# A change to a kernel

A Trainium2 kernel in raw Bass. Each change is traced through the code before it is run; then its result is given, and at the end why.

## The inputs

From the reference program:

~~~python
D_MODEL = 1024
BATCH = 1
SEQ = 256
DEPTH = 2
HEAD_DIM = 64
ATTN_WIDTH = D_MODEL // 2
N_Q_HEADS = ATTN_WIDTH // HEAD_DIM
N_KV_HEADS = 2
GQA_GROUP = N_Q_HEADS // N_KV_HEADS
KV_WIDTH = N_KV_HEADS * HEAD_DIM
WINDOW = 128
BLOCK = 128
N_BUCKETS = 32
MAX_DISTANCE = 128
SSM_GROUP_CH = 16
SSM_WIDTH = D_MODEL // 2
SSM_GROUPS = SSM_WIDTH // SSM_GROUP_CH
SSM_STATE = 64
DT_MIN = 1e-3
DT_MAX = 1e-1
N_BRANCHES = 2
IN_COLS = ATTN_WIDTH + 2 * KV_WIDTH + SSM_WIDTH + N_BRANCHES * D_MODEL
D_FF = 2816
N_EXPERTS = 8
TOP_K = 2
D_FF_EXPERT = 3584
N_DENSE = (DEPTH + 1) // 2
N_MOE = DEPTH // 2
PLE_DIM = 256
DEEPNORM_ALPHA = (2 * DEPTH) ** 0.25
DEEPNORM_BETA = (8 * DEPTH) ** -0.25
LN_EPS = 1e-5
NEG_INF = -1e30
kernel_name = "hybrid_swa_s5_moe_deepnorm"
~~~

The reference program's inputs, by name, type and shape:

~~~text
x: float32 [1, 256, 1024]
p: float32 [2, 1, 256, 256]
rel_bias: float32 [32, 8]
w_in: float32 [2, 1024, 3328]
attn_sinks: float32 [2, 8]
ssm_lambda_re: float32 [2, 32, 64]
ssm_lambda_im: float32 [2, 32, 64]
ssm_log_dt: float32 [2, 32]
ssm_b_re: float32 [2, 32, 64, 16]
ssm_b_im: float32 [2, 32, 64, 16]
ssm_c_re: float32 [2, 32, 16, 64]
ssm_c_im: float32 [2, 32, 16, 64]
ssm_d: float32 [2, 512]
w_glu: float32 [2, 512, 512]
b_glu: float32 [2, 512]
w_branch_attn: float32 [2, 512, 1024]
w_branch_ssm: float32 [2, 512, 1024]
w_out: float32 [2, 1024, 1024]
ln1_g: float32 [2, 1024]
ln1_b: float32 [2, 1024]
ffn_w_gate_up: float32 [1, 1024, 5632]
ffn_w_down: float32 [1, 2816, 1024]
moe_router: float32 [1, 1024, 8]
moe_w_gate_up: float32 [1, 8, 1024, 7168]
moe_w_down: float32 [1, 8, 3584, 1024]
ple_w_proj: float32 [2, 256, 1024]
ple_w_gate: float32 [2, 1024, 1024]
ln2_g: float32 [2, 1024]
ln2_b: float32 [2, 1024]
~~~

## The kernel

This version passes the check below. Parts that the changes do not touch are left out, as marked.

~~~python
from contextlib import ExitStack
import numpy as np
import concourse.bass as bass
from concourse import mybir
F32 = mybir.dt.float32
F32R = mybir.dt.float32r
I32 = mybir.dt.int32
U32 = mybir.dt.uint32
ALU = mybir.AluOpType
ACT = mybir.ActivationFunctionType
AX = mybir.AxisListType.X
P = 128
D = 1024
SEQ = 256
# ... lines 15 to 20 left out
SG, SCH, SST = 32, 16, 64
CL = 4
NC = SEQ // CL
ST = SG * SST // P
DFF, DFE, NE, PLE = 2816, 3584, 8, 256
# ... lines 26 to 73 left out
def program(nc, x, xT_in, pT_in, relb, hot_in, const_in, sinks, lre_in, lim_in, ldt_in, bc_in,
# ... lines 75 to 77 left out
    with ctx:
        BASE, END = 16512, 229344
        top = [0]
        def place(name, shape, dt=F32, at=None):
            n = int(np.prod(shape[1:]))
            if at is None:
# ... lines 84 to 87 left out
        def sem(name):
            return ctx.enter_context(nc.semaphore(name))
# ... lines 90 to 105 left out
        npass = place("npass", [1, 8], I32)
# ... lines 107 to 163 left out
        at = [0]
        def cut(n, *dims, reset=None):
            if reset is not None:
# ... lines 167 to 184 left out
        local_at = at[0]
        local = cut(ST * 32, ST)
        prod_at = at[0]
        assert prod_at == PROD_AT
        prod = cut(4 * 512, 4)
        vw = cut(4 * 512, 4)
        assert at[0] == CPOW_AT
        cpow = cut(2 * ST * CL * 32, 2).rearrange("p r (a t c) -> p r a t c", a=ST, t=CL)
        assert at[0] == SHIFTED_AT
        shifted = cut(ST * SEQ, ST)
        assert at[0] == TURNS_AT
        turns = cut(2 * ST * NC, 2, ST)
        assert at[0] == RAW_AT
        raw = cut(4 * ST * SCH, 4, ST)
        assert at[0] <= ARENA // 8 * 8
        bpow = cut(2 * ST * P, 2, reset=prod_at).rearrange("p r (a k c) -> p r a k c", a=ST, k=CL)
        c0 = (cut(2 * ST * 32, 2, ST, reset=pr_at), xb[:, 1, :].rearrange("p (r a c) -> p r a c", r=2, a=ST))
        yT = cut(4 * SEQ, 4, reset=gin_at + 8 * SEQ)
        ltmp = local.rearrange("p a c -> p (a c)")
        uT = xb[:, 0, :].rearrange("p (c n) -> p c n", c=4)
        xs = (xb[:, 1, :].rearrange("p (r n) -> p r n", r=2), vw[:, 0:2, :])
        ga, sT = (prod[:, 2 * i:2 * i + 2, :].rearrange("p a (t n) -> p (a t) n", t=2) for i in range(2))
        mtmp = vw.rearrange("p a b -> p (a b)")[:, 0:6 * SEQ].rearrange("p (b c n) -> p b c n", b=2, c=3)
        rows = cut(HEADS * BIAS_W, HEADS, reset=0)
        relb_sb = cut(HEADS * P, HEADS)
        assert at[0] <= 16 * SEQ and BIAS_W <= ST * 32
        hot_sb = cut(BIAS_W, reset=local_at)
        def sm(i, n=32, j=0):
            return small[:, i, j:j + n]
        (LRE, LIM, LDT, DT, RR, TH, K1, K2, SN, SH, CS, NR, NI, DEN, CRE, CIM) = range(16)
        PWR, PWI = 16, 24
        LAR, LAI, RHO, R2 = 40, 44, SH, K2
        sm_d, sm_hb = sm(32, 8), sm(33, 8)
        sink = sm(34, 16)
        half_neg = sm(35, 1, 16)
        norm_stat = [small[:, b, 0:12].rearrange("p (a b) -> p a b", a=2) for b in range(NB)]
        norm_mv, norm_veps, norm_rstd = ([sm(b, n, j) for b in range(NB)] for n, j in ((2, 12), (1, 14), (1, 15)))
        mx, esk, den, neg_mx = (sm(37, 8, 8 * i) for i in range(4))
        lgt = small[:, 38, 0:16].rearrange("p (a b) -> p a b", a=2)
        top = small[:, 38, 16:32].rearrange("p (a b) -> p a b", a=2)
        selm = small[:, 39, 0:16].rearrange("p (a b) -> p a b", a=2)
        oh = small[:, 33, 8:24].rearrange("p (a b) -> p a b", a=2)
        topf = small[:, 32, 8:24].rearrange("p (a b) -> p a b", a=2)
        gts = sm(35, 6, 20)
        cnt = sm(36, 2, 12)
        slot_gate = sm(36, 1, 28)
        psum = ctx.enter_context(nc.psum_tensor("psum", [P, 8, 512], F32))
        bank = [psum[:, i, :] for i in range(8)]
        def halves(b):
            return bank[b][:, :].rearrange("p (a b) -> p a b", a=2)
        OUT_BANKS = (2, 3, 5, 6)
        MAP_BANKS = ((4, 5, 6, 7), (0, 1, 4, 7))
        HIDDEN_BANKS = ((0, 1), (4, 7))
        GATHER_BANKS = (4, 7, 1, 0)
        landed = [sem(f"unit_landed{i}") for i in range(RING)]
        unit_used = sem("unit_used")
        xI_hi, xI_lo, x_turned = sem("layer_input_hi_ready"), sem("layer_input_lo_ready"), sem("layer_input_turned")
        ga_hi, ga_lo, s_hi, s_lo = sem("gelu_hi_ready"), sem("gelu_lo_ready"), sem("s_hi_ready"), sem("s_lo_ready")
        a_lo, m_hi, m_lo, v_ready = sem("a_lo_ready"), sem("merged_hi_ready"), sem("merged_lo_ready"), sem("values_by_channel_ready")
        hi_ready, lo_ready = sem("unit_hi_ready"), sem("unit_lo_ready")
        xT_hi, xT_lo, pT_hi, pT_lo = sem("xT_hi_ready"), sem("xT_lo_ready"), sem("pT_hi_ready"), sem("pT_lo_ready")
        rt_hi, rt_lo = sem("router_hi_ready"), sem("router_lo_ready")
# ... lines 247 to 252 stand in the diff
        bias_ps, bias_row, bias_out = sem("bias_row_ready"), sem("bias_row_copied"), sem("bias_row_stored")
        pt_dma, ln_dma, rt_dma, out_dma = sem("ple_input_landed"), sem("ln_landed"), sem("router_landed"), sem("out_stored")
        dve_step, pool_step, final_step = sem("vector_step"), sem("pool_step"), sem("vector_final_step")
        exp_in, exp_out = sem("prep_for_scalar"), sem("prep_from_scalar")
        turns_used = sem("turns_used")
        params_ready, turns_ready, raw_dma, zeroed = sem("params_ready"), sem("turns_ready"), sem("state_maps_landed"), sem("zeroed")
        bpow_ready, cpow_ready = sem("input_powers_ready"), sem("output_powers_ready")
        gin_full, gin_ready = sem("input_maps_turned"), sem("input_maps_ready")
        local_full, local_ready, shifted_ready = sem("local_maps_full"), sem("local_maps_ready"), [sem("shifted_by_scalar"), sem("shifted_by_pool")]
        g_full = sem("gemm_group_full")
        g_free = [sem("gemm_bank0_free"), sem("gemm_bank1_free")]
        u_ready, bu_full, bu_free = sem("u_ready"), sem("bu_full"), sem("bu_free")
        xs_ready, y_full = sem("states_ready"), sem("y_full")
        gelu_in, gelu_th, gelu_ready = sem("gelu_arg_ready"), sem("gelu_tanh_ready"), sem("gelu_ready")
        glu_th, s_ready = sem("glu_tanh_ready"), sem("s_ready")
        qk_ready = sem("qkv_ready")
        sc_full, sc_read = sem("scores_full"), sem("scores_read")
        soft_in, soft_exp, probs = sem("logits_ready"), sem("exp_ready"), sem("probs_ready")
        pt_full, pt_ready, av_full, a_ready = sem("probsT_full"), sem("probsT_ready"), sem("av_full"), sem("a_ready")
        m_ready, o_full, var_ready, rstd_ready = sem("merged_ready"), sem("out_full"), sem("var_ready"), sem("rstd_ready")
        ln_ready, xT_ready, ln_used = sem("ln_ready"), sem("xT_ready"), sem("ln_used")
        rl_copied = sem("router_logits_copied")
        t_full, pp_read = sem("normed_turned"), sem("ple_proj_read")
        pg_th, res_ready = sem("ple_tanh_ready"), sem("residual_ready")
        h_th, h_ready = sem("hidden_tanh_ready"), sem("hidden_ready")
        routed = sem("router_banks_read")
        r_full, sel_ready, pos_full, pass_ready = sem("router_full"), sem("selection_ready"), sem("positions_full"), sem("passes_ready")
        pickw_ready = sem("weighted_pick_ready")
        pick_ready, x_free = sem("pick_ready"), [sem("slot_bank5_free"), sem("slot_bank6_free")]
        x_full, xg_ready, hT_ready, spread_ready = sem("slot_group_full"), sem("gathered_ready"), sem("hiddenT_ready"), sem("spread_ready")
        left_full = sem("expert_out_left_half_full")
        rows_done = sem("rows_of_all_experts_done")
        spread_full, outer_added = sem("spread_out_full"), sem("expert_out_added")
        xb_hi, xb_parted, first_hi, first_lo, staged = sem("normed_hi_ready"), sem("normed_in_two_parts"), sem("first_rows_hi_ready"), sem("first_rows_lo_ready"), sem("gathered_staged")
        ye_hi, ye_lo, gate_read = sem("expert_out_hi_ready"), sem("expert_out_lo_ready"), sem("expert_gate_read")
        block = ctx.enter_context(nc.Block())
        def of_layer(u):
            return (0, u) if u < LAYER_UNITS else (1, u - LAYER_UNITS)
        def ring_slot(u):
            i = of_layer(u)[1]
            return i % MIXER_RING if i < MIXER_UNITS else RING_ORDER[(i - MIXER_UNITS) % RING]
        landing, lands = {}, [0] * RING
        for u in range(MOE_BASE + NE * EXPERT_UNITS):
            lands[ring_slot(u)] += 1
            landing[u] = lands[ring_slot(u)]
        last_in = {ring_slot(u): u for u in range(LAYER_UNITS)}
        def arrived(eng, u, laps=0):
            eng.wait_ge(landed[ring_slot(u)], 16 * landing[u] + laps * 16)
        CHUNKS = ESTEPS // 2 + 1
        def units_of(kind, j):
            return 2 if kind == "d" or j == CHUNKS - 1 else 4
        def numbered(seq, base):
            at = {}
            for x in seq:
                at[x] = base
                base += units_of(*x)
            return at, base
        FIRST = (("g", 0), ("u", 0))
        STEPS = (("g", 1), ("d", 0), ("u", 1), ("d", 1), ("g", 2), ("d", 2), ("u", 2), ("d", 3), ("g", 3), ("d", 4), ("u", 3), ("d", 5))
        AHEAD = (("g", 0), ("d", ESTEPS - 1), ("u", 0))
        order_first, EXPERT_BASE = numbered(FIRST, MOE_BASE)
        order, AHEAD_BASE = numbered(STEPS, EXPERT_BASE)
# ... lines 315 to 334 left out
        def split_used(eng, u, laps=0):
# ... lines 336 to 352 left out
                return hi_place[HI_PLACE[l][i]], ringr[:, ring_slot(u), :]
            if u < MOE_BASE:
                return wh[:, u % SPLIT, :], wl[:, u % SPLIT, :] if l else ringr[:, ring_slot(u), :]
            n = buffer_at[(u - EXPERT_BASE) % EXPERT_UNITS]
            return wh_spare[:] if n == SPLIT else wh[:, n, :], wl[:, n, :]
        def hi_free(eng, u, laps):
            l, i = of_layer(u)
            if u >= MOE_BASE:
                if buffer_user[u] is not None:
                    split_used(eng, buffer_user[u], laps * RING)
                return
            if i >= MIXER_UNITS:
                if i >= MIXER_UNITS + SPLIT:
                    split_used(eng, u - SPLIT, laps * RING)
                return
            where = HI_PLACE[l][i]
            before = [j for j in HI_PLACE[l] if j < i and HI_PLACE[l][j] == where]
            if before:
                split_used(eng, l * LAYER_UNITS + max(before))
            elif where == "late":
                eng.wait_ge(y_full, 2 * l + 2)
            elif where == "turns":
                eng.wait_ge(xs_ready, 2 * l + 2)
            elif l and where == "norm":
                split_used(eng, LAYER_UNITS + 13)
            elif l:
                split_used(eng, last_in[int(where[4:])] if where != "early" else LAYER_UNITS - 1)
        def make_hi(eng, u, laps=0):
            arrived(eng, u, laps)
            hi_free(eng, u, laps)
            eng.activation(parts(u)[0], ring[:, ring_slot(u), :], ACT.Copy).then_inc(hi_ready, 1)
        def make_lo(eng, u, laps=0):
            eng.wait_ge(hi_ready, split_index(u) + 1 + laps * RING)
            hi, lo = parts(u)
            eng.tensor_tensor(lo, ring[:, ring_slot(u), :], hi.bitcast(F32), ALU.subtract).then_inc(lo_ready, 1)
        def group_full(eng, l, g):
            if g in UNIT_OF_GROUP:
                split_used(eng, l * LAYER_UNITS + UNIT_OF_GROUP[g])
            else:
                eng.wait_ge(g_full, 8 * l + PLACE_IN_FULL[g])
        class Chain:
            def __init__(self, eng, s):
                self.eng, self.sem, self.n, self.base = eng, s, 0, 0
            def link(self, ins):
                ins.then_inc(self.sem, 1)
                self.n += 1
                self.eng.wait_ge(self.sem, self.base + self.n)
        def make_turns(eng, link, temps, l):
            co, si = turns[:, 0], turns[:, 1]
            eng.memset(co[:, :, 0:1], 1.0)
            link(eng.memset(si[:, :, 0:1], 0.0))
            for j in range(6):
                k = 1 << j
                n = min(ST, 256 // k)
                for a in range(0, ST, n):
                    s0 = l * ST + a
                    wr = small[:, PWR + 2 + j, s0:s0 + n].unsqueeze(2).to_broadcast([P, n, k])
                    wi = small[:, PWI + 2 + j, s0:s0 + n].unsqueeze(2).to_broadcast([P, n, k])
                    t1, t2 = (t[:, 0:n * k].rearrange("p (a b) -> p a b", a=n) for t in temps)
                    c_in, c_out, s_in, s_out = co[:, a:a + n, 0:k], co[:, a:a + n, k:2 * k], si[:, a:a + n, 0:k], si[:, a:a + n, k:2 * k]
                    eng.tensor_tensor(c_out, c_in, wr, ALU.mult)
                    eng.tensor_tensor(t1, s_in, wi, ALU.mult)
                    eng.tensor_tensor(s_out, s_in, wr, ALU.mult)
# ... lines 416 to 421 stand in the diff
            return (small[:, r:r + k, l * ST + a:l * ST + a + n].rearrange("p k a -> p a k").unsqueeze(3).to_broadcast(wide)
                    for r in (LAR, LAI))
        def input_powers(eng, link, l, temps, n):
            for rows_, cols_ in halves_of:
                for ri in range(2):
                    link(eng.tensor_copy(bpow[rows_, ri, :, 0, cols_], raw[rows_, ri]))
            k = CL - 1
            for a in range(0, ST, n):
                lr, li = powers(l, a, n, k)
                br, bi = (raw[:, i, a:a + n].unsqueeze(2).to_broadcast([P, n, k, SCH]) for i in range(2))
                t1, t2 = (t[:, 0:n * k * SCH].rearrange("p (a k c) -> p a k c", a=n, k=k) for t in temps)
                for ri, (f1, f2, op) in enumerate(((lr, li, ALU.subtract), (li, lr, ALU.add))):
                    eng.tensor_tensor(t1, br, f1, ALU.mult)
                    link(eng.tensor_tensor(t2, bi, f2, ALU.mult))
                    for rows_, cols_ in halves_of:
                        link(eng.tensor_tensor(bpow[rows_, ri, a:a + n, 1:, cols_], t1[rows_], t2[rows_], op))
            eng.nop().then_inc(bpow_ready, 1)
        def output_maps(eng, link, l, temps):
            wide = [P, ST, SCH]
            kr, ki = (small[:, r, l * ST:(l + 1) * ST].unsqueeze(2).to_broadcast(wide) for r in (CRE, CIM))
            t = [v[:, 0:ST * SCH].rearrange("p (a c) -> p a c", a=ST) for v in temps]
            eng.tensor_tensor(t[0], raw[:, 2], kr, ALU.mult)
            eng.tensor_tensor(t[1], raw[:, 3], ki, ALU.mult)
            eng.tensor_tensor(t[2], raw[:, 2], ki, ALU.mult)
            link(eng.tensor_tensor(t[3], raw[:, 3], kr, ALU.mult))
            eng.tensor_tensor(raw[:, 0], t[0], t[1], ALU.subtract)
            link(eng.tensor_tensor(t[2], t[2], t[3], ALU.add))
            link(eng.tensor_scalar(raw[:, 1], t[2], -1.0, None, ALU.mult))
            for rows_, cols_ in halves_of:
                for ri in range(2):
                    link(eng.tensor_copy(c0[l][rows_, ri, :, cols_], raw[rows_, ri]))
            eng.nop().then_inc(cpow_ready, 1)
        def output_powers(eng, link, l, temps, n, starts):
            for a in starts:
                lr, li = powers(l, a, n, CL)
                cr, ci = (raw[:, i, a:a + n].unsqueeze(2).to_broadcast([P, n, CL, SCH]) for i in range(2))
                t1, t2 = (t[:, 0:n * CL * SCH].rearrange("p (a k c) -> p a k c", a=n, k=CL) for t in temps)
                for ri, (f1, f2, op) in enumerate(((li, lr, ALU.add), (lr, li, ALU.subtract))):
                    eng.tensor_tensor(t1, ci, f1, ALU.mult)
                    link(eng.tensor_tensor(t2, cr, f2, ALU.mult))
                    for rows_, cols_ in halves_of:
                        link(eng.tensor_tensor(cpow[rows_, ri, a:a + n, :, cols_], t1[rows_], t2[rows_], op))
            if a + n == ST:
                eng.nop().then_inc(cpow_ready, 1)
        def shift_inputs(copy, g, quarters, done):
            src = uT.rearrange("p c (m t) -> p c m t", t=CL)
            dst = shifted.rearrange("p (c q) (m t) -> p c q m t", q=4, t=CL)
            for q in quarters:
                for k in range(CL):
                    ins = copy(dst[32 * k:32 * k + 32, 2 * g:2 * g + 2, q, :, k:CL], src[32 * q:32 * q + 32, 2 * g:2 * g + 2, :, 0:CL - k])
            ins.then_inc(done, 1)
        def dense_units(l):
            def cols(w, c, n=256):
                return w.rearrange("(k p) n -> p k n", p=P)[:, :, c:c + n]
            def krows(w, k, n=2):
                return w.rearrange("(k p) n -> p k n", p=P)[:, k:k + n, :]
            wi = w_in[l]
            yield from (cols(wi, c) for c in (768, 1024, 0, 256, 512))
            yield from (cols(wi, c) for c in range(1280, 3072, 256))
            yield cols(w_glu[l], 0, 512)
            yield cols(wi, 3072)
            yield from (cols(w, c, 512) for c in (0, 512) for w in (w_ba[l], w_bs[l]))
            yield from (krows(w_out[l], k) for k in range(0, KD, 2))
# ... lines 485 to 487 left out
        def _(sp):
            for row, src in ((LDT, ldt_in), (LIM, lim_in), (LRE, lre_in)):
# ... lines 490 to 508 left out
            def small_loads():
                sp.dma_start(raw.rearrange("p a b c -> p (a b c)"), bc_in[0]).then_inc(raw_dma, 16)
                sp.dma_start(cst[:], const_in[:, :]).then_inc(const_dma, 16)
                for dst, src in ((sm_d, d_in), (sm_hb, bglu_in), (sink, sinks)):
                    sp.dma_start(dst, src).then_inc(prep_in, 16)
# ... lines 514 to 584 left out
            for n, (b, part) in enumerate(((0, slice(0, D)), (1, slice(0, D // 2)), (1, slice(D // 2, D)))):
                sp.wait_ge(ln_ready, 3 * NB + n + 1)
                sp.dma_start(out.rearrange("(b p) d -> p b d", p=P)[:, b, part], xa[:, b, part]).then_inc(out_dma, 16)
            sp.wait_ge(out_dma, 16 * 3)
        @block.tensor
        def _(pe):
# ... lines 591 to 594 left out
            def product(dst, ah, al, u, rows, k, c, n, first, last):
                bh, bl = weights(u, rows, k, c, n)
                pe.matmul(dst, ah, bh, start=first, stop=False, skip_group_check=True)
                pe.matmul(dst, ah, bl, start=False, stop=False, skip_group_check=True)
                return pe.matmul(dst, al, bh, start=False, stop=last, skip_group_check=True)
            def product_by_column(dst, bh, bl, u, rows, k, c, first, last):
                ah, al = weights(u, rows, k, c, P)
                pe.matmul(dst, ah, bh, start=first, stop=False, skip_group_check=True)
                pe.matmul(dst, ah, bl, start=False, stop=False, skip_group_check=True)
                return pe.matmul(dst, al, bh, start=False, stop=last, skip_group_check=True)
# ... lines 605 to 646 left out
            def gather_rows(ps, q):
                for d in range(2):
                    dc = 2 * q + d
                    for b in range(NB):
                        for part in (xbh, xbl):
                            mm = pe.matmul(ps[:, d * 2 * P:(d + 1) * 2 * P], part[:, b, dc * P:(dc + 1) * P], pick[:, b, :],
                                           start=(b == 0 and part is xbh), stop=(b == NB - 1 and part is xbl))
# ... lines 654 to 656 left out
            for l in range(DEPTH):
# ... lines 658 to 662 left out
                def project(kind):
# ... lines 664 to 671 left out
                    for t in range(2):
                        dst = b[:, t * SEQ:(t + 1) * SEQ]
                        if u == 0 and t:
                            arrived(pe, u)
                        for k in range(KD):
                            if u == 0 and t == 0 and k == KD // 2:
                                pe.wait_ge(xT_rest, 16)
                            if l:
                                mm = product_by_column(dst, xTh[:, k, :], xIl[:, k, :], u, KD, k, t * P, k == 0, k == KD - 1)
                            else:
                                mm = pe.matmul(dst, w[:, k, t * P:(t + 1) * P], xT[:, k, :], start=(k == 0), stop=(k == KD - 1))
# ... lines 683 to 725 left out
                def scores(r):
# ... lines 727 to 731 left out
                    for j, h in enumerate(hs):
                        q = HD * (h % 2)
                        if n == 0:
                            dst = bank[5 + j % 2][:, (j // 2) * P:(j // 2 + 1) * P]
                        else:
                            dst = halves(5 + j % 2)[:, j // 2, :]
                        mm = pe.matmul(dst, qT[q:q + HD, h // 2, n * P:(n + 1) * P], kT[q:q + HD, h // 4, 0:(n + 1) * P],
# ... lines 739 to 835 left out
                def by_token_halves(u, n, banks, hi, lo, before={}, first_block=None):
                    for i in range(n):
                        pe.wait_ge(lo_ready, split_index(u + i) + 1)
                        for m in range(2):
                            if before.get((i, m)) is not None:
                                before[i, m]()
                            for j in range(4):
                                k, o = (m, j) if i or first_block is None else (j % 2, 2 * m + j // 2)
# ... lines 844 to 860 left out
                def turn(src, b):
                    pe.wait_ge(ln_ready, b + 1 + (NB if src is xa else 2 * NB * l))
                    for q in range(2):
# ... lines 864 to 866 left out
                        mm.then_inc(x_turned if src is xa else t_full, 1)
# ... lines 868 to 876 left out
                if l == 1:
                    def router_logits():
                        pe.wait_ge(rt_lo, 1)
                        pe.wait_ge(pp_read, 3)
                        dst = bank[0][0:NE, 0:SEQ]
                        for k in range(KD):
                            pe.matmul(dst, rth[:, k, :], xTh[:, k, :], start=(k == 0), stop=False)
                            pe.matmul(dst, rtl[:, k, :], xTh[:, k, :], start=False, stop=False)
                            mm = pe.matmul(dst, rth[:, k, :], xTl[:, k, :], start=False, stop=(k == KD - 1))
# ... lines 886 to 908 left out
                if l == 0:
                    def up(s, lap, par, free):
                        if free is not None:
# ... lines 912 to 959 left out
            def project(c, o, u, it, mid=None):
                n, w = units_of("g", c), 1 if c == CHUNKS - 1 else 2
                rows_ = KD // n
                for i in range(n):
                    if i == n // 2 and mid is not None:
# ... lines 965 to 972 left out
            def gate(c, u, it, done, mid=None):
                if done is not None:
                    pe.wait_ge(gate_read, done)
                project(c, 0, u, it, mid)
            def up(c, u, it, done, mid=None):
                if done is not None:
# ... lines 979 to 986 left out
            def down(i, u, it, mid=None):
# ... lines 988 to 990 left out
                for kk in range(2):
                    if kk and mid is not None:
# ... lines 993 to 1024 left out
            def ending(e, p, last=False):
# ... lines 1026 to 1039 left out
                def scatter(ps, b, o):
                    part = slice(o * 512, (o + 1) * 512)
                    pe.matmul(ps, spread[:, b, :], yeh[:, part], start=True, stop=False)
                    return pe.matmul(ps, spread[:, b, :], yel[:, part], start=False, stop=True)
# ... lines 1044 to 1064 left out
        def _(act):
# ... lines 1066 to 1073 left out
            def copy_maps(l):
                for n in range(8):
                    act.wait_ge(gin_full, 8 * l + n + 1)
                    dst = gin[:, 2 * n:2 * n + 2].rearrange("p a r n -> p (a r n)")
                    act.activation(dst, bank[MAP_BANKS[l][n % 4]][:, :], ACT.Copy).then_inc(gin_ready, 1)
# ... lines 1079 to 1081 left out
            for l in range(DEPTH):
# ... lines 1083 to 1094 left out
                def exp_probs(r):
# ... lines 1096 to 1099 left out
                    for j in range(w):
                        part = lg8[:, j, :] if n == 0 else lg[:, j, :]
                        ins = act.activation(part, part, ACT.Exp, bias=neg_mx[:, j:j + 1], accum_out=den[:, j:j + 1])
# ... lines 1103 to 1291 left out
            def some_hi(kind, c, n0, n1, it, where=None):
                u = (order if where is None else where)[(kind, c)]
# ... lines 1294 to 1313 left out
                hidden_tanh(2, it, order[("g", 2)], lap)
                some_hi("u", 2, 0, 4, it), hidden_hi(3, 7, e, p), some_hi("d", 3, 0, 2, it)
                some_hi("g", 3, 0, 2, it), some_hi("d", 4, 0, 1, it), hidden_hi(4, 8, e, p), some_hi("d", 4, 1, 2, it)
                hidden_tanh(3, it, order[("g", 3)], lap)
                some_hi("u", 3, 0, 2, it), some_hi("d", 5, 0, 1, it), hidden_hi(5, 9, e, p), some_hi("d", 5, 1, 2, it)
                make_hi(act, AHEAD_BASE, it * (EXPERT_UNITS // RING))
            def ending(e, p, second, last=False):
                lap = e * EXPERT_UNITS
                if last:
                    hidden_hi(ESTEPS - 1, 0, e, p)
                    some_hi("d", ESTEPS - 1, 1, 2, e, order_last)
                    ends = order_last
                else:
                    rows_hi(e, p, second)
                    some_hi("g", 0, 1, 4, e, order_ahead), hidden_hi(ESTEPS - 1, 0, e, p)
                    some_hi("d", ESTEPS - 1, 0, 2, e, order_ahead)
                    hidden_tanh(0, e + 1, order_ahead[("g", 0)], lap)
                    some_hi("u", 0, 0, 2, e, order_ahead)
                    ends = order_ahead
                for o in range(2):
                    if o == 0:
                        act.wait_ge(left_full, e + 1)
                    else:
                        split_used(act, ends[("d", ESTEPS - 1)] + 1, lap)
                    act.activation(yeh[:, o * 512:(o + 1) * 512], bank[2 + o][:, :], ACT.Copy, scale=slot_gate).then_inc(ye_hi, 1)
                if not last:
                    some_hi("u", 0, 2, 4, e, order_ahead), some_hi("g", 1, 0, 2, e + 1)
            some_hi("u", 0, 0, 2, 0, order_first)
            hidden_tanh(0, 0, order_first[("g", 0)], 0)
            some_hi("u", 0, 2, 4, 0, order_first), some_hi("g", 1, 0, 2, 0)
            middle(0, -1, 0)
            ending(0, 0, 1)
            middle(1, 0, 0)
            act.wait_ge(pass_ready, 1)
            pairs = act.value_load(npass[0:1, 0:1], min_val=NE // 2 - 1, max_val=NE - 1)
            with act.Fori(0, pairs) as pair:
                stage(pair + 1)
                with act.Fori(0, 2) as h:
                    e = 2 * pair + h + 1
                    ending(e, pair + 1, h)
                    middle(e + 1, e, pair + 1)
            ending(2 * pairs + 1, pairs, 0, True)
        @block.gpsimd
        def _(pool):
            c = Chain(pool, pool_step)
            c.link(pool.memset(half_neg, -0.5))
            def load_ln(n):
                if n:
                    pool.wait_ge(ln_used, 2 * n)
                pool.dma_start(lnp[:], ln_in[n]).then_inc(ln_dma, 16)
            def zero(*views, piece=ST * SEQ):
                for v in views:
                    for a in range(0, v.shape[-1], piece):
                        ins = pool.memset(v[:, a:min(a + piece, v.shape[-1])], 0.0)
                ins.then_inc(zeroed, 1)
            def zero_maps(l, piece=ST * SEQ):
                zero(bpow.rearrange("p r a k c -> p (r a k c)"), piece=piece)
                zero(cpow.rearrange("p r a t c -> p (r a t c)"), c0[l].rearrange("p r a c -> p (r a c)"), piece=piece)
            def root(n):
                for b in range(NB):
                    pool.wait_ge(var_ready, NB * n + b + 1)
                    pool.tensor_tensor(norm_rstd[b], norm_veps[b], half_neg, ALU.pow).then_inc(rstd_ready, 1)
            zero_maps(0, 2 * SEQ)
# ... lines 1377 to 1382 stand in the diff
                    if l:
                        pool.wait_ge(zeroed, 4)
                    shift_inputs(pool.tensor_copy, g, (2, 3), shifted_ready[1])
                split_used(pool, l * LAYER_UNITS + 17)
                load_ln(2 * l)
                pool.wait_ge(pT_lo, l + 1)
                if l == 0:
                    root(0)
                    load_ln(1)
                    split_used(pool, MIXER_UNITS)
                    zero(shifted.rearrange("p a n -> p (a n)"))
                    pool.dma_start(pT[:], pT_in[1].rearrange("(k p) n -> p k n", p=P)).then_inc(pt_dma, 16)
                    pool.wait_ge(res_ready, 1)
                    zero_maps(1)
                    pool.wait_ge(zeroed, 6)
                    pool.wait_ge(raw_dma, 32)
                    temps = [xb[:, 0, 256 * i:256 * i + 256] for i in range(4)]
                    wide = (xb[:, 0, 0:512], xb[:, 0, 512:1024])
                    input_powers(pool, c.link, 1, wide, 8)
                    output_maps(pool, c.link, 1, temps)
                    output_powers(pool, c.link, 1, wide, 8, (0, 8))
                    pool.wait_ge(turns_used, 1)
                    make_turns(pool, c.link, temps[0:2], 1)
                    pool.nop().then_inc(turns_ready, 1)
                    root(1)
                else:
                    pool.dma_start(rt, router.rearrange("(k p) n -> p k n", p=P)).then_inc(rt_dma, 16)
                    root(2)
            pool.wait_ge(pass_ready, 1)
            pool.wait_ge(rows_done, 1)
            load_ln(3)
            for b in range(NB):
                pool.wait_ge(var_ready, 3 * NB + b + 1)
                pool.tensor_tensor(norm_rstd[b], norm_veps[b], half_neg, ALU.pow).then_inc(rstd_ready, 1)
        @block.vector
# ... lines 1418 to 1446 stand in the diff
            dve.tensor_copy(sm(PWR), sm(CS))
            link(dve.tensor_copy(sm(PWI), sm(SN)))
            for j in range(7):
                a, b = sm(PWR + j), sm(PWI + j)
                dve.tensor_tensor(sm(K1), a, a, ALU.mult)
                dve.tensor_tensor(sm(K2), b, b, ALU.mult)
                link(dve.tensor_tensor(sm(PWI + j + 1), a, b, ALU.mult))
# ... lines 1454 to 1459 stand in the diff
            dve.tensor_tensor(sm(LAR + 1), sm(R2), sm(PWR + 1), ALU.mult)
            dve.tensor_tensor(sm(LAI + 1), sm(R2), sm(PWI + 1), ALU.mult)
            link(dve.tensor_tensor(sm(RHO), sm(R2), sm(R2), ALU.mult))
            dve.tensor_tensor(sm(LAR + 3), sm(RHO), sm(PWR + 2), ALU.mult)
            dve.tensor_tensor(sm(LAI + 3), sm(RHO), sm(PWI + 2), ALU.mult)
            dve.tensor_tensor(sm(LAR + 2), sm(LAR + 1), sm(LAR), ALU.mult)
            dve.tensor_tensor(sm(LAI + 2), sm(LAR + 1), sm(LAI), ALU.mult)
            dve.tensor_tensor(sm(NR), sm(LAI + 1), sm(LAI), ALU.mult)
            link(dve.tensor_tensor(sm(NI), sm(LAI + 1), sm(LAR), ALU.mult))
            dve.tensor_tensor(sm(LAR + 2), sm(LAR + 2), sm(NR), ALU.subtract)
            link(dve.tensor_tensor(sm(LAI + 2), sm(LAI + 2), sm(NI), ALU.add))
            scratch_a, scratch_b = xb[:, 1, :], lg.rearrange("p a b -> p (a b)")
            dve.wait_ge(raw_dma, 16)
            dve.wait_ge(zeroed, 1)
            input_powers(dve, link, 0, (scratch_a, scratch_b), ST)
            link(dve.tensor_tensor(sm(NR), sm(RR), sm(CS), ALU.mult))
            link(dve.tensor_scalar(sm(NR), sm(NR), -1.0, None, ALU.add))
            link(dve.tensor_tensor(sm(NI), sm(RR), sm(SN), ALU.mult))
            link(dve.tensor_tensor(sm(DEN), sm(LRE), sm(LRE), ALU.mult))
            link(dve.tensor_tensor(sm(K1), sm(LIM), sm(LIM), ALU.mult))
            link(dve.tensor_tensor(sm(DEN), sm(DEN), sm(K1), ALU.add))
            link(dve.reciprocal(sm(DEN), sm(DEN)))
            link(dve.tensor_tensor(sm(CRE), sm(NR), sm(LRE), ALU.mult))
            link(dve.tensor_tensor(sm(K1), sm(NI), sm(LIM), ALU.mult))
            link(dve.tensor_tensor(sm(CRE), sm(CRE), sm(K1), ALU.add))
            link(dve.tensor_tensor(sm(CRE), sm(CRE), sm(DEN), ALU.mult))
            link(dve.tensor_tensor(sm(CIM), sm(NI), sm(LRE), ALU.mult))
            link(dve.tensor_tensor(sm(K1), sm(NR), sm(LIM), ALU.mult))
            link(dve.tensor_tensor(sm(CIM), sm(CIM), sm(K1), ALU.subtract))
            link(dve.tensor_tensor(sm(CIM), sm(CIM), sm(DEN), ALU.mult))
            dve.wait_ge(prep_in, 48)
            dve.tensor_scalar(sm_hb, sm_hb, 0.5, None, ALU.mult).then_inc(params_ready, 1)
            def layer_norm(n, sums, src, dst):
                for b in range(NB):
                    sums(b)
                    for h in range(2):
                        link(dve.bn_stats(norm_stat[b][:, h, :], src[:, b, h * 512:(h + 1) * 512]))
                    link(dve.bn_aggr(norm_mv[b], norm_stat[b]))
                    dve.tensor_scalar(norm_veps[b], norm_mv[b][:, 1:2], EPS, None, ALU.add).then_inc(var_ready, 1)
                dve.wait_ge(ln_dma, 16 * (n + 1))
                for b in range(NB):
                    link(dve.scalar_tensor_tensor(out=dst[:, b, :], in0=src[:, b, :], scalar=norm_mv[b][:, 0:1], in1=lnp[:, 0, :],
                                                  op0=ALU.subtract, op1=ALU.mult))
                    dve.wait_ge(rstd_ready, NB * n + b + 1)
                    dve.scalar_tensor_tensor(out=dst[:, b, :], in0=dst[:, b, :], scalar=norm_rstd[b], in1=lnp[:, 1, :],
                                             op0=ALU.mult, op1=ALU.add).then_inc(ln_ready, 1)
                dve.wait_ge(ln_ready, NB * (n + 1))
                dve.nop().then_inc(ln_used, NB)
            def gated_input(l, b):
                dve.wait_ge(pp_read, 2 * (l + 1))
                dve.wait_ge(pg_th, 2 * l + 2 - b)
                gate = pth[l][b][:].rearrange("p o n -> p (o n)")
                link(dve.scalar_tensor_tensor(out=xa[:, b, :], in0=gate, scalar=1.0, in1=xa[:, b, :], op0=ALU.add, op1=ALU.mult))
            def add_residual(b, normed=xb):
                link(dve.scalar_tensor_tensor(out=xa[:, b, :], in0=normed[:, b, :], scalar=ALPHA, in1=xa[:, b, :], op0=ALU.mult, op1=ALU.add))
            def first_picks():
                for b in range(NB):
                    dve.tensor_scalar(pick[:, b, 0:P], iota, posm[:, b, 0:1], None, ALU.is_equal).then_inc(pick_ready, 1)
                    dve.tensor_scalar(pick[:, b, P:], iota, posm[:, b, 1:2], None, ALU.is_equal).then_inc(pick_ready, 1)
                for b in range(NB):
                    dve.tensor_scalar(pickw[:, b, :], iota, posm[:, b, 0:1], comb[:, b, 0:1], ALU.is_equal, ALU.mult).then_inc(pickw_ready, 1)
            def route():
                dve.wait_ge(r_full, 1)
# ... lines 1523 to 1560 left out
            for l in range(DEPTH):
# ... lines 1562 to 1571 left out
                def scan_states(b, between=None):
# ... lines 1573 to 1577 left out
                    co, si = (turns[:, i, 8 * b:8 * b + 8, :].rearrange("p a m -> p (a m)") for i in range(2))
                    re, im = bank[2][:, :], bank[3][:, :]
                    dve.wait_ge(bu_full, n + 1)
                    dve.tensor_tensor(prod[:, 0, :], re, co, ALU.mult)
                    dve.tensor_tensor(prod[:, 1, :], im, si, ALU.mult)
                    dve.tensor_tensor(prod[:, 2, :], im, co, ALU.mult)
# ... lines 1584 to 1593 left out
                    if between is not None:
                        early_lo(between)
                    dve.tensor_tensor(prod[:, 0, :], vw[:, 2, :], co, ALU.mult)
                    dve.tensor_tensor(prod[:, 1, :], vw[:, 3, :], si, ALU.mult)
                    dve.tensor_tensor(prod[:, 2, :], vw[:, 2, :], si, ALU.mult)
                    link(dve.tensor_tensor(prod[:, 3, :], vw[:, 3, :], co, ALU.mult))
# ... lines 1600 to 1638 left out
                def attended_lo(r):
# ... lines 1640 to 1642 left out
                    part = (slice(None), slice(c, c + w), slice(n * P, (n + 1) * P))
                    dve.tensor_tensor(aTl[part], bank[7][:, 0:w * P].rearrange("p (c n) -> p c n", c=w), aTh[part].bitcast(F32),
# ... lines 1645 to 1720 left out
                def mixed(b):
# ... lines 1722 to 1725 left out
                    for o in range(2):
                        part = xa[:, b, o * 512:(o + 1) * 512]
                        link(dve.scalar_tensor_tensor(out=part, in0=bank[OUT_BANKS[2 * b + o]][:, :], scalar=0.5, in1=part,
                                                      op0=ALU.mult, op1=ALU.add))
                layer_norm(2 * l, mixed, xa, xb)
                for i in range(4):
# ... lines 1732 to 1736 left out
                    part = (slice(None), slice(4 * q, 4 * q + 4), slice(b * P, (b + 1) * P))
                    dve.tensor_tensor(xTl[part], bank[OUT_BANKS[i]][:, :].rearrange("p (k n) -> p k n", k=4), xTh[part].bitcast(F32),
# ... lines 1739 to 1767 left out
                if l == 0:
# ... lines 1769 to 1785 left out
                    def fed_forward(b):
# ... lines 1787 to 1790 left out
                        for o in range(2):
                            part = xa[:, b, o * 512:(o + 1) * 512]
                            link(dve.tensor_tensor(part, bank[OUT_BANKS[2 * b + o]][:, :], part, ALU.add))
                    layer_norm(1, fed_forward, xa, xa)
                    for i in range(4):
                        dve.wait_ge(xI_hi, i + 1)
                        b, q = i // 2, i % 2
                        part = (slice(None), slice(4 * q, 4 * q + 4), slice(b * P, (b + 1) * P))
                        dve.tensor_tensor(xIl[part], bank[OUT_BANKS[i]][:, :].rearrange("p (k n) -> p k n", k=4), xTh[part].bitcast(F32),
                                          ALU.subtract).then_inc(xI_lo, 1)
            def some_lo(kind, c, n0, n1, it, where=None):
                u = (order if where is None else where)[(kind, c)]
# ... lines 1803 to 1853 left out
            def ending(e, p, second, last=False):
# ... lines 1855 to 1870 left out
                for o in range(2):
                    part = slice(o * 512, (o + 1) * 512)
                    dve.wait_ge(ye_hi, 2 * e + o + 1)
                    dve.scalar_tensor_tensor(out=yel[:, part], in0=bank[2 + o][:, :], scalar=slot_gate, in1=yeh[:, part].bitcast(F32),
# ... lines 1875 to 1879 left out
                for o in range(2):
                    dve.wait_ge(x_full, 10 * e + 4 * p + 7 + 1 + o + 1 + EARLY)
                    part = xa[:, 0, o * 512:(o + 1) * 512]
                    link(dve.tensor_tensor(part, bank[5 + o % 2][:, :], part, ALU.add))
                    dve.nop().then_inc(x_free[o % 2], 1)
                some_lo("g", 1, 2, 4, e + 1)
                for o in range(2):
                    dve.wait_ge(spread_full, 2 * e + o + 1)
                    part = xa[:, 1, o * 512:(o + 1) * 512]
                    dve.tensor_tensor(part, bank[2 + o][:, :], part, ALU.add).then_inc(outer_added, 1)
# ... lines 1890 to 1934 left out
            def normed(b, n):
# ... lines 1936 to 1938 left out
                for i in range(n):
                    part = slice(i * D // n, (i + 1) * D // n)
                    dve.scalar_tensor_tensor(out=xa[:, b, part], in0=xa[:, b, part], scalar=norm_rstd[b], in1=lnp[:, 1, part],
# ... lines 1942 to 1993 left out
~~~

## The check

Each version is built for the chip and then run in the instruction-level simulator with its race detector on. The run must end, and the outputs must be finite and agree with the reference within bounds. A version can fail by a data race, a semaphore race, a deadlock, NaN or inf, wrong values, a read of memory that it has not written, or a refusal by the build. The simulator fills memory that was never written with NaN and refuses most reads of bytes that still belong to an earlier tile. The race detector takes semaphore waits and drains, with what follows from them, as order. Queue order serves between TensorE's matmuls and transposes, except in the row-tile case below; on another engine it does not order a compute instruction's write after an earlier compute instruction's read, whatever the distance. It also counts as data races, when nothing orders them, two engines on one PSUM bank and 32-partition quadrant, reads included; two matmuls from different row tiles of one tiling mode into one bank and quadrant; and two Pool instructions in which different Q7 cores both read or both write the same 16 partitions, the cores being counted from each operand's start partition. A wait on an engine's compute instruction covers its earlier compute instructions. Most reads of SBUF or PSUM bytes last written under another tensor's name are refused, padding included.

## Change 1, to the kernel above

~~~diff
--- before.py
+++ after.py
@@ -247,6 +247,7 @@
         hid_full, hid_hi, hT_lo, xg_lo = sem("hidden_product_ready"), sem("hidden_hi_ready"), sem("hiddenT_lo_ready"), sem("gathered_lo_ready")
         prep_in, const_dma, x_dma, bias_dma = sem("prep_landed"), sem("const_landed"), sem("x_landed"), sem("bias_moved")
         angle_dma, table_dma, xT_dma = sem("state_parameters_landed"), sem("bias_tables_landed"), sem("transposed_input_landed")
+        decay_arg, decay_ready = sem("decay_exponent_ready"), sem("decay_ready")
         left_landed, xT_rest = sem("left_half_of_first_unit_landed"), sem("rest_of_transposed_input_landed")
         powers_ready, bias_banks = sem("powers_ready"), (7, 6, 5, 4)
         lg8 = lg.rearrange("p a (b n) -> p (a b) n", n=P)
@@ -416,6 +417,23 @@
                     link(eng.tensor_tensor(t2, c_in, wi, ALU.mult))
                     eng.tensor_tensor(c_out, c_out, t1, ALU.subtract)
                     link(eng.tensor_tensor(s_out, s_out, t2, ALU.add))
+        def exp_accurate(eng, link, dst, src, t1, t2, t3):
+            link(eng.tensor_scalar(t1, src, -87.0, 88.0, ALU.max, ALU.min))
+            link(eng.tensor_scalar(t2, t1, 1.4426950408889634, 12582912.0, ALU.mult, ALU.add))
+            link(eng.tensor_scalar(t2, t2, -12582912.0, None, ALU.add))
+            for part in (-0.693359375, 2.12194440e-4):
+                if eng is nc.vector:
+                    link(eng.scalar_tensor_tensor(out=t1, in0=t2, scalar=part, in1=t1, op0=ALU.mult, op1=ALU.add))
+                else:
+                    link(eng.tensor_scalar(t3, t2, part, None, ALU.mult))
+                    link(eng.tensor_tensor(t1, t1, t3, ALU.add))
+            link(eng.tensor_scalar(t3, t1, 1 / 5040.0, 1 / 720.0, ALU.mult, ALU.add))
+            for co in (1 / 120.0, 1 / 24.0, 1 / 6.0, 0.5, 1.0, 1.0):
+                link(eng.tensor_tensor(t3, t3, t1, ALU.mult))
+                link(eng.tensor_scalar(t3, t3, co, None, ALU.add))
+            link(eng.tensor_scalar(t2, t2, 127.0, 8388608.0, ALU.add, ALU.mult))
+            link(eng.tensor_copy(t1.bitcast(I32), t2))
+            return eng.tensor_tensor(dst, t3, t1, ALU.mult)
         halves_of = ((slice(0, SST), slice(0, SCH)), (slice(SST, P), slice(SCH, 2 * SCH)))
         def powers(l, a, n, k):
             wide = [P, n, k, SCH]
@@ -1377,6 +1395,9 @@
             zero(shifted.rearrange("p a n -> p (a n)"), piece=2 * SEQ)
             pool.wait_ge(zeroed, 3)
             pool.dma_start(pT[:], pT_in[0].rearrange("(k p) n -> p k n", p=P)).then_inc(pt_dma, 16)
+            pool.wait_ge(decay_arg, 1)
+            exp_accurate(pool, c.link, sm(RR), sm(RR), sm(NR), sm(NI), sm(DEN)).then_inc(decay_ready, 1)
+            pool.wait_ge(decay_ready, 1)
             for l in range(DEPTH):
                 for g in range(2):
                     pool.wait_ge(u_ready, 2 * l + g + 1)
@@ -1418,29 +1439,15 @@
         def _(dve):
             c = Chain(dve, dve_step)
             link = c.link
-            def exp_accurate(dst, src, t1, t2, t3):
-                link(dve.tensor_scalar(t1, src, -87.0, 88.0, ALU.max, ALU.min))
-                link(dve.tensor_scalar(t2, t1, 1.4426950408889634, 12582912.0, ALU.mult, ALU.add))
-                link(dve.tensor_scalar(t2, t2, -12582912.0, None, ALU.add))
-                link(dve.scalar_tensor_tensor(out=t1, in0=t2, scalar=-0.693359375, in1=t1, op0=ALU.mult, op1=ALU.add))
-                link(dve.scalar_tensor_tensor(out=t1, in0=t2, scalar=2.12194440e-4, in1=t1, op0=ALU.mult, op1=ALU.add))
-                link(dve.tensor_scalar(t3, t1, 1 / 5040.0, 1 / 720.0, ALU.mult, ALU.add))
-                for co in (1 / 120.0, 1 / 24.0, 1 / 6.0, 0.5, 1.0, 1.0):
-                    link(dve.tensor_tensor(t3, t3, t1, ALU.mult))
-                    link(dve.tensor_scalar(t3, t3, co, None, ALU.add))
-                link(dve.tensor_scalar(t2, t2, 127.0, 8388608.0, ALU.add, ALU.mult))
-                link(dve.tensor_copy(t1.bitcast(I32), t2))
-                link(dve.tensor_tensor(dst, t3, t1, ALU.mult))
             dve.wait_ge(angle_dma, 48)
-            exp_accurate(sm(DT), sm(LDT), sm(NR), sm(NI), sm(DEN))
+            link(exp_accurate(dve, link, sm(DT), sm(LDT), sm(NR), sm(NI), sm(DEN)))
+            dve.tensor_tensor(sm(RR), sm(LRE), sm(DT), ALU.mult).then_inc(decay_arg, 1)
             link(dve.tensor_tensor(sm(TH), sm(LIM), sm(DT), ALU.mult))
             link(dve.tensor_scalar(sm(K1), sm(TH), 0.15915494309189535, 12582912.0, ALU.mult, ALU.add))
             link(dve.tensor_scalar(sm(K1), sm(K1), -12582912.0, None, ALU.add))
             for part in (6.28125, 1.9340515136718750e-3, 1.2556659146e-06):
                 link(dve.scalar_tensor_tensor(out=sm(TH), in0=sm(K1), scalar=-part, in1=sm(TH), op0=ALU.mult, op1=ALU.add))
             dve.tensor_scalar(sm(TH), sm(TH), -3.1415925, 3.1415925, ALU.max, ALU.min).then_inc(exp_in, 1)
-            link(dve.tensor_tensor(sm(K1), sm(LRE), sm(DT), ALU.mult))
-            exp_accurate(sm(RR), sm(K1), sm(NR), sm(NI), sm(DEN))
             dve.wait_ge(exp_out, 2)
             link(dve.tensor_tensor(sm(CS), sm(SH), sm(SH), ALU.mult))
             link(dve.tensor_scalar(sm(CS), sm(CS), -2.0, 1.0, ALU.mult, ALU.add))
@@ -1454,6 +1461,7 @@
                 dve.tensor_tensor(sm(PWR + j + 1), sm(K1), sm(K2), ALU.subtract)
                 link(dve.tensor_scalar(sm(PWI + j + 1), sm(PWI + j + 1), 2.0, None, ALU.mult))
             dve.nop().then_inc(powers_ready, 1)
+            dve.wait_ge(decay_ready, 1)
             link(dve.tensor_tensor(sm(R2), sm(RR), sm(RR), ALU.mult))
             dve.tensor_tensor(sm(LAR), sm(RR), sm(CS), ALU.mult)
             dve.tensor_tensor(sm(LAI), sm(RR), sm(SN), ALU.mult)
~~~

### Trace

1. The hunks in order.
 - Hunk 1 adds two semaphores, `decay_arg` and `decay_ready`.
 - Hunk 2 moves `exp_accurate` to program scope with `eng` and `link` parameters, gives it a branch without `scalar_tensor_tensor`, and returns its last instruction unlinked.
 - Hunk 3 makes Pool wait on `decay_arg`, run the exponential on row RR (4) with scratch rows NR (11), NI (12) and DEN (13), increment `decay_ready`, and wait on it.
 - Hunk 4 removes the local function and the second exponential from DVE, and makes DVE write `LRE*DT` into RR, incrementing `decay_arg`.
 - Hunk 5 adds `dve.wait_ge(decay_ready, 1)` before the R2 line.

2. Semaphore budget. The printed `sem(...)` names come to roughly 120, plus RING. The Trainium skill (overview) gives 256 per NeuronCore, so two more are unlikely to matter. The exact total cannot be formed from the printed lines.

3. The DVE call. `link(exp_accurate(dve, link, sm(DT), sm(LDT), ...))` links every inner instruction, and the outer `link` links the final `tensor_tensor(dst, t3, t1, mult)`. So DT is complete before `dve.tensor_tensor(sm(RR), sm(LRE), sm(DT), ALU.mult)`. LRE, LIM and LDT are covered by `dve.wait_ge(angle_dma, 48)`, three loads of 16.

4. Does `eng is nc.vector` hold for the block argument `dve`? If it holds, the two fused instructions are the old ones. If it does not, DVE takes the other branch: t3 = t2*part, then t1 = t1+t3, both linked. There t3 is scratch not yet holding the polynomial; `link(eng.tensor_scalar(t3, t1, 1 / 5040.0, ...))` overwrites it afterwards. Both branches give the same reduction, so the identity test cannot change correctness.

5. Arithmetic on Pool for one value. Take src = -0.02.
 - t1 = -0.02. t2 = -0.0289 + 12582912 rounds to 12582912, and after the subtraction it is 0.
 - Both reductions add 0, so t1 stays -0.02.
 - The polynomial starts from 1/5040*t1 + 1/720. Six rounds of multiply and add with 1/120, 1/24, 1/6, 0.5, 1, 1 finish the degree-7 series, about 0.9802.
 - t2 = (0+127)*8388608 = 1065353216, exact in fp32. The copy to `t1.bitcast(I32)` writes integer 0x3F800000, which reads back as 1.0. The product is 0.9802.
 - For n = -1 the integer is 126*2^23, also exact, and the constants -0.693359375 and 2.12194440e-4 sum to -ln 2.
 The separate multiply and add stand in for the two-op form here, and any difference in rounding would be far below any plausible bound.

6. In-place use: src and dst are both `sm(RR)`. The first Pool instruction reads RR into t1, and its link waits before anything further. Only the last instruction writes RR. The write after read is therefore ordered by some twenty links between them, not by queue order.

7. Operands on Pool. All are SBUF rows of `small`, 128 partitions from partition 0, 32 columns of fp32. No PSUM appears, so the GpSimd ban on PSUM is respected. `scalar_tensor_tensor` is kept off Pool by the branch when `eng` is Pool. `tensor_scalar`, `tensor_tensor` and `tensor_copy` already run on Pool in `output_maps`. Among the new points are the max/min pair and the fp32 to int32 copy. Each is an ordinary elementwise form; the Trainium skill does not list them op by op. The Q7 core rule is met because every operand starts at partition 0, so each core touches only its own 16 partitions; the links also order each pair.

8. Scratch conflict: can DVE touch NR, NI, DEN or RR while Pool holds them? DVE's first exponential used NR, NI and DEN, all finished before the RR multiply that raises `decay_arg` to 1. Pool starts after `pool.wait_ge(decay_arg, 1)`. Between that multiply and hunk 5's wait, DVE writes TH, K1, CS, rows PWR to PWR+7 (16 to 23), PWI to PWI+7 (24 to 31) and K2, and besides these reads LIM, DT, SH and SN. Rows 4, 11, 12 and 13 do not occur there. After `dve.wait_ge(decay_ready, 1)`, R2 = RR*RR reads the finished value, and the later `sm(NR)`, `sm(NI)` and `sm(DEN)` writes come behind that wait. The increment sits on Pool's last instruction, whose predecessors are linked, so Pool's reads of the scratch are covered too.

9. Waits lost with the removed block. The old K1 = LRE*DT followed the TH clamp. Without it, DVE goes from the clamp to `dve.wait_ge(exp_out, 2)`. The clamp increments `exp_in`, and no printed DVE line reads TH afterwards. K1's last reader in the TH loop is linked, so the next K1 write, `tensor_tensor(sm(K1), a, a, mult)`, has no open read before it. CS depends on SH, which `exp_out` covers. The ACT lines writing SN and SH are left out, but their handshake is unchanged.

10. R2 is an alias of K2. The loop's last trip, j = 6, reads K2 in `tensor_tensor(sm(PWR + j + 1), sm(K1), sm(K2), subtract)`, unlinked, but the following linked `tensor_scalar` on PWI+7 is a later DVE instruction and its wait covers the earlier one. Overwriting K2 with R2 is ordered.

11. Could the handshake deadlock? Pool before the new wait issues the memsets and `pool.wait_ge(zeroed, 3)`: `zero_maps(0)` gives 2 and `shifted` gives 1, so it passes without another engine. DVE reaches `decay_arg` needing only `angle_dma`. DVE's wait on `decay_ready` needs only Pool's chain. ACT's part needs `exp_in`, raised before that. `dve.wait_ge(zeroed, 1)` is met earlier still. Pool's later `u_ready` work is only delayed. There is no cycle.

12. Semaphore values. `decay_arg` and `decay_ready` each get one increment in total. `pool_step` is counted by the Chain: 1 after `half_neg`, then one per linked instruction with the wait at the same number, and the final instruction uses `decay_ready` instead, so the count stays aligned for `input_powers` later. `dve_step` shrinks together with its own `n`. Unprinted lines that might use an absolute count cannot be checked.

13. Weighing. The riskiest new access is Pool's use of NR, NI, DEN and RR while DVE is still preparing powers. It is closed on one side by `pool.wait_ge(decay_arg, 1)` and on the other by `dve.wait_ge(decay_ready, 1)` ahead of R2. What remains is a build objection to a Pool instruction form, for which nothing printed speaks. The forecast is that the version passes.

Verdict before the run: it passes the check (chance of passing: 90 in 100).

### Result

The version passed the check. It also gave the right result on a Trainium2 chip.

## Why change 1 passed

A near version failed with a data race:

~~~text
RaceCondition: Serialization hazard (Pool instruction with Q7 core 4 reading SBUF partitions 64-79 then Pool instruction with Q7 core 0 reading SBUF partitions 64-79): the earlier instruction is Pool instruction #56 and engine Pool is only synchronized with Pool instructions through #55 when the current instruction issues; two Q7 cores both reading, or both writing, the same 16 SBUF partitions at the same time can corrupt data and hang the Pool engine (seen on trn2 hardware). Make the Pool engine wait for the earlier instruction's completion before it issues the current one.
Earlier instruction:
[cut]
~~~

From that version to this one:

~~~diff
--- before.py
+++ after.py
@@ -1398,4 +1398,5 @@
             pool.wait_ge(decay_arg, 1)
             exp_accurate(pool, c.link, sm(RR), sm(RR), sm(NR), sm(NI), sm(DEN)).then_inc(decay_ready, 1)
+            pool.wait_ge(decay_ready, 1)
             for l in range(DEPTH):
                 for g in range(2):
~~~

The tightest place is the hand-over on Pool from the exponential to the first `shift_inputs`. `exp_accurate` returns its final `eng.tensor_tensor(dst, t3, t1, ALU.mult)` unlinked, and the call attaches `.then_inc(decay_ready, 1)` in place of `c.link`, so Pool itself does not yet wait for it.

That instruction covers partitions 0-127 from start 0, so core 4 reads 64-79. The next Pool compute instruction is the copy with `q` = 2, whose source is `src[32 * q:32 * q + 32, ...]`, starting at partition 64. There core 0 reads 64-79.

`pool.wait_ge(decay_ready, 1)` makes Pool wait for its own last instruction before that copy. The near version lacks only this line. Its message names core 4, then core 0, on partitions 64-79, with Pool synchronized through #55 while the earlier instruction is #56. The cut message does not name the pair; #56 is likely that last multiply, and the later one the `q` = 2 copy. The intervening `u_ready` wait evidently did not cover it.

The rule comes from the message and the stated check, with cores counted from the operand's start. The same wait on DVE, before `sm(R2)`, orders the scratch rows between the two engines.

The trace in hindsight. No step reached the deciding place. Steps 8 and 11 close the DVE and Pool hand-over and the deadlock question correctly, but the wait on Pool after the exponential is only listed in step 1.

Step 7 is false in its reason that the Q7 core rule is met "because every operand starts at partition 0". The links do order each pair inside the Pool exponential, which has 22 linked instructions and a 23rd that increments `decay_ready` instead, as step 12 notes. The pair of that 23rd with the first shift copy, whose source starts at partition 64, is not ordered by a link but by `pool.wait_ge(decay_ready, 1)`. Step 13's "What remains is a build objection" passes over the same pair. Step 7 tested only the new operands, all starting at 0.

The result settles the Pool instruction forms left open in steps 7 and 13, and the semaphore total in step 2. Steps 2, 9 and 12 rested partly on left-out lines.

To carry over. When a compute chain is moved onto Pool, compare its last, unlinked instruction with the next Pool instruction already there: if their operands start at different partitions, two Q7 cores may read the same 16 partitions, so look for a Pool wait on that last instruction.
